# A change to a kernel

A Trainium2 kernel in raw Bass. Each change is traced through the code before it is run; then its result is given, and at the end why.

## The inputs

From the reference program:

~~~python
D_MODEL = 1024
BATCH = 1
SEQ = 256
DEPTH = 1
DA_HEADS = 8
DA_HEAD_DIM = 64
DA_V_DIM = 2 * DA_HEAD_DIM
DA_QK_W = DA_HEADS * 2 * DA_HEAD_DIM
DA_V_W = DA_HEADS * DA_V_DIM
Q_BLOCK = 128
DIL_PAIRS = ((128, 1), (512, 4), (2048, 16))
DIL_HEADS_PER_GROUP = 4
DIL_HEADS = DIL_HEADS_PER_GROUP * len(DIL_PAIRS)
DIL_HEAD_DIM = 64
DIL_W = DIL_HEADS * DIL_HEAD_DIM
DIL_OUT_W = DIL_HEADS_PER_GROUP * DIL_HEAD_DIM
N_BRANCH = 2
IN_COLS = 2 * DA_QK_W + DA_V_W + 3 * DIL_W + N_BRANCH * D_MODEL
ROPE_THETA = 500000.0
ROT_DIM = 16
D_FF = 2816
EPS = 1e-6
NEG = -1e30
N_META = 16
D_HY = 512
HY_GROUPS = 8
HY_SHORT = 3
HY_EMB = 33
HY_BANDS = (HY_EMB - 1) // 2
HY_FFN = 64
HY_TARGET = 1e-2
HY_DECAY_HI = 0.3
HY_DECAY_LO = 1.5
D_RG = 1024
RG_HEADS = 8
RG_HEAD_DIM = D_RG // RG_HEADS
RG_CONV = 4
RG_C = 8.0
PEER_HEADS = 8
N_KEYS = 128
N_EXPERTS = N_KEYS * N_KEYS
D_KEY = 256
D_HALF = D_KEY // 2
PEER_TOPK = 16
PEER_CHUNK = 16
D_IN = 3 * D_HY + 2 * D_RG + 2 * D_MODEL
def setup_inputs(seed=0):
    out = dict(first_inputs(seed))
    for name, value in second_inputs(seed + 1).items():
        if name != "x":
            out[name + "_2"] = value
    return out
def setup_inputs(seed=0):
    import zlib
    import numpy as np
    out = dict(_drawn_inputs(seed))
    spreads = {}
    factors = {'g_final_2': 8.287,
     'g_mix_2': 2.815,
     'b_gate_2': 7.675,
     'hy_conv_b_2': 2.895,
     'hy_b1_2': 2.889,
     'hy_freq_2': 8.0,
     'rg_gate_b_2': 27.47,
     'g_ffn_2': 30.728,
     'rg_conv_b_2': 6.03}
    for name, (base, spread) in spreads.items():
        noise = np.random.default_rng([zlib.crc32(name.encode()), seed]).standard_normal(out[name].shape)
        drawn = base * np.exp(spread * noise) if base else spread * noise
        out[name] = __import__('jax').numpy.asarray(drawn.astype(out[name].dtype))
    for name, factor in factors.items():
        out[name] = (out[name] * factor).astype(out[name].dtype)
    return out
~~~

## The kernel

This version passes the check below. Parts that the changes do not touch are left out, as marked.

~~~python
import math
from contextlib import ExitStack
import numpy as np
import concourse.bass as bass
from concourse import mybir
F32 = mybir.dt.float32
F32R = mybir.dt.float32r
I32 = mybir.dt.int32
U32 = mybir.dt.uint32
BF16 = mybir.dt.bfloat16
ALU = mybir.AluOpType
ACT = mybir.ActivationFunctionType
AX = mybir.AxisListType
P = 128
D = 1024
KT = D // P
T = 256
NM = 16
L = T + NM
FF = 2816
FT = FF // P
EPS = 1e-6
DA_H = 8
DH = 64
DIL = ((1, 64), (4, 64), (16, 64))
DIL_H = 4
# ... lines 27 to 31 left out
HYT = HY // P
HB = 16
FW = 64
RT = D // P
# ... lines 36 to 43 left out
NS = 6
NW = 3
EARLY = 4
CW = 1024
# ... lines 48 to 54 left out
START, N_CHUNKS = {}, 0
for _name, _n in STAGES:
    START[_name] = N_CHUNKS
    N_CHUNKS += _n
def _split_plan():
    by, hi, lo, before, slot = [], [], [], [], []
# ... lines 61 to 112 left out
def build(nc, x_d, meta_d, pos_d, stream_d, cols_d, w1_d, w2_d, w3_d, zt_d, decay_d, dft_d, idft_d, mask_d, sq_d, keys_d, out_d):
    with ExitStack() as ctx:
# ... lines 115 to 120 left out
        def sem(name):
            return ctx.enter_context(nc.semaphore(name))
# ... lines 123 to 125 left out
        sq = sb("sq", [P, KT, L])
        cols = sb("cols", [P, N_COLS])
        square = sb("square", [P, 3, P])
        ident, swap, ones = square[:, 0, :], square[:, 1, :], square[:, 2, :]
        stat = sb("stat", [P, 2, 32])
        rstd_out = sb("rstd_out", [P, L])
        root_t, rstd_t = stat[:, 0, 0:3], stat[:, 1, 0:3]
        sub_root_t, sub_rstd_t = stat[:, 0, 16:32], stat[:, 1, 16:32]
        small = sb("small", [P, 256])
# ... lines 135 to 140 left out
        ring_lo = over("ring_lo", "ring", 0, [P, NS, CW])
# ... lines 142 to 150 left out
        ps = ctx.enter_context(nc.psum_tensor("ps", [P, 8, 512], F32))
# ... lines 152 to 164 left out
        def col(name, n=0):
            at = COL[name] + n
            return cols[:, at:at + 1]
# ... lines 168 to 202 left out
        raw, rot = s.take(2, T), s.take(2, T)
        qk = s.take(28, T)
        va, vd = s.take(2, D), s.take(2, 3 * DIL_H * DH)
# ... lines 206 to 216 left out
        ffn_act = ffn_part[:, 0, :, :], ffn_part[:, 1, :, :]
# ... lines 218 to 260 left out
        assert s.at <= TOP_AT + 42 * NK
        gates_all = arena[:, :].rearrange("p (e t) -> p e t", t=T)
# ... lines 263 to 268 stand in the diff
        lo_pool, lo_dve = sem("lo_pool"), sem("lo_dve")
        h_hi, h_lo = sem("h_hi"), sem("h_lo")
# ... lines 271 to 273 left out
        loaded_cols, loaded_square, loaded_pos = sem("loaded_cols"), sem("loaded_square"), sem("loaded_pos")
# ... lines 275 to 278 left out
        sq_ready, sq_added = sem("sq_ready"), sem("sq_added")
        ssq_ready, std_ready = sem("ssq_ready"), sem("std_ready")
        rstd_ready, rstd_spread = sem("rstd_ready"), sem("rstd_spread")
# ... lines 282 to 287 stand in the diff
        flt_pe, flt_arg, flt_sin, flt_k = sem("flt_pe"), sem("flt_arg"), sem("flt_sin"), sem("flt_k")
        lam_prod, lam_sum, lam_exp = sem("lam_prod"), sem("lam_sum"), sem("lam_exp")
# ... lines 290 to 292 left out
        qk_ready = sem("qk_ready")
        va_copied, vd_copied, gate_copied = sem("va_copied"), sem("vd_copied"), sem("gate_copied")
# ... lines 295 to 315 left out
        tok_summed, tok_std, tok_rstd = sem("tok_summed"), sem("tok_std"), sem("tok_rstd")
# ... lines 317 to 319 left out
        def acc(n):
            return ps[:, n // 2, (n % 2) * T:(n % 2 + 1) * T]
# ... lines 322 to 327 left out
        def real(buf, k):
            return buf[:, k, NM:L]
        def ffn_up(base, j):
            return base + (1 if j == 0 else 3 * j)
        def ffn_down(base, j):
            return base + (3 * FT - 1 if j == FT - 1 else 3 * j + 4)
        def hi_part(c):
            if c >= START["experts"]:
                return peer_hi[:, SLOT[c], :]
            if SLOT[c] >= 2 * NW:
# ... lines 338 to 348 stand in the diff
            return ps[:, (1, 3)[n] if n < 2 else 4 + n % 2, :]
        def squares_at(n):
            return squared if n in (0, 2, 4) else sq
# ... lines 352 to 366 left out
            return sum(1 for n in range(N_EARLY, e) if joins(n))
        def joins(e):
# ... lines 369 to 374 stand in the diff
            return ps[:, 4 + 2 * t + b, j * P:(j + 1) * P]
        def quad_bank(q):
# ... lines 377 to 379 left out
        def _(sp):
            def part(n):
# ... lines 382 to 384 left out
            part(0)
            part(1)
# ... lines 387 to 391 left out
            sp.dma_start(square[:], sq_d).then_inc(loaded_square, 16)
# ... lines 393 to 409 left out
        def _(pool):
# ... lines 411 to 443 left out
            pool.wait_ge(x_ready, 8 * 4)
# ... lines 445 to 459 left out
        def _(act_e):
# ... lines 461 to 466 left out
            act_e.dma_start(cols[:], cols_d).then_inc(loaded_cols, 16)
# ... lines 468 to 474 stand in the diff
            def sqrt_table():
                A(spare, eps_full, ACT.Sqrt)
            def gained(n, name, half):
                for k in range(KT):
                    if k == 2:
                        root(n, T, half)
                    A(h[:, k, 0:T], acc(k), ACT.Copy, scale=col(name, k)).then_inc(gy_ready, 1)
# ... lines 482 to 496 stand in the diff
                    act_e.wait_ge(chunk_done, later(BEFORE[c] + 1, i, step))
                A(hi_part(c), ring[:, c % NS, :], ACT.Copy).then_inc(hi_ready, 1)
            todo = [0]
            def hi_to(c):
                for n in range(todo[0], c + 1):
                    if BY[n]:
                        hi(n)
                todo[0] = c + 1
            def input_hi(ready, w=T):
                for k in range(KT):
                    act_e.wait_ge(h_ready, ready + k + 1)
                    A(h_parts[0][:, k, L - w:L], h[:, k, L - w:L], ACT.Copy).then_inc(h_hi, 1)
# ... lines 509 to 511 left out
            for k in range(KT):
                if k % 2 == 0:
                    act_e.wait_ge(loaded_part[k // 2], 16)
                A(h_parts[0][:, k, NM:L], real(x, k), ACT.Copy, scale=col("g_pre_ffn1", k)).then_inc(h_hi, 1)
# ... lines 516 to 526 left out
            def ffn(f, base):
# ... lines 528 to 561 left out
                with act_e.Fori(0, (FT - plain) // 2) as i:
                    for m in (plain, plain + 1):
                        turn(m, i, 2)
                todo[0] = base + 3 * FT + 2
            ffn(0, START["ffn1"])
# ... lines 567 to 584 stand in the diff
                hi_to(START["qk"] + n + 5)
                between(n)
            hi_to(START["vd"] + 4)
            act_e.wait_ge(chunk_done, START["vd"])
            act_e.wait_ge(r_kept, 2)
# ... lines 590 to 595 stand in the diff
                    act_e.wait_ge(da_mixed, 2 * (hd - 1))
                for c in range(2):
                    for q in range(2):
                        A(da_p[:, hd % 2, 2 * c + q, :], ps[:, 2 * (hd % 2) + c, q * T:(q + 1) * T], ACT.Exp,
                          bias=small[:, 64 + 8 * (hd % 2) + 2 * c + q:65 + 8 * (hd % 2) + 2 * c + q], scale=DH ** -0.5,
                          accum_out=small[:, 80 + 8 * (hd % 2) + 2 * c + q:81 + 8 * (hd % 2) + 2 * c + q]).then_inc(da_exp, 1)
            da_exps(0)
            for hd in range(DA_H):
                if hd + 1 < DA_H:
                    da_exps(hd + 1)
                hi_to(START["gates"] + hd + 3)
# ... lines 607 to 609 left out
                A(da_at[:, hd % 2, :], ps[:, 6, :], ACT.Copy).then_inc(da_tcopied, 1)
            def dl_exps(j):
                act_e.wait_ge(dl_nbias, j + 1)
                o = 98 + 10 * (j % 2)
                for q in range(2):
                    A(dl_p[j % 2][:, :, q, :], dl_p[j % 2][:, :, q, :], ACT.Exp, bias=small[:, o + 2 + q:o + 3 + q], scale=DH ** -0.5,
                      accum_out=small[:, o + 6 + q:o + 7 + q]).then_inc(dl_exp, 1)
# ... lines 617 to 639 left out
            for hd in range(DA_H):
                act_e.wait_ge(oa_ready, hd + 1)
                A(oa_parts[:, 0, hd, :], oa[:, hd, :], ACT.Copy).then_inc(oa_hi, 1)
# ... lines 643 to 647 left out
            for n in range(KT):
                hi_to(START["proj_a"] + n + 3)
                act_e.wait_ge(merged_ready, n + 1)
                A(merged_parts[:, 0, n, :], mix_bank(n), ACT.Copy).then_inc(merged_hi, 1)
            for b in range(KT // 2):
                hi_to(START["out1"] + 2 * b + 4)
                if b == KT // 2 - 1:
                    hi_to(START["ffn2"] + 3)
                    sqrt_table()
                act_e.wait_ge(chunk_done, START["out1"] + 2 * b + 2)
                squared_in(3, 2 * b, acc(2 * b))
                squared_in(3, 2 * b + 1, acc(2 * b + 1))
            gained(3, "g_post_mix", False)
            for k in range(KT):
                act_e.wait_ge(x_ready, KT + k + 1)
                scaled_hi(4, k, "g_pre_ffn2")
            hi_to(START["ffn2"] + 4)
            root(4, T)
# ... lines 666 to 679 stand in the diff
            for n in range(RT):
                if n < EARLY:
                    act_e.wait_ge(early_scaled, n + 1)
                else:
                    act_e.wait_ge(chunk_done, START["rgx"] + n + 1)
                for d in range(2):
                    A(xc[d][:, n, :], in2_bank(n)[:, 0 if d == 0 else NM:L], ACT.Identity, scale=col("rg_conv_w_2", 4 * d * RT + n), bias=col("rg_conv_b_2", d * RT + n)).then_inc(rg_tap, 1)
                hi_to(START["rgx"] + n + 5)
            for n in range(12):
                part = (2, 1, 0)[n // 4] * HYT + n % 4
                act_e.wait_ge(chunk_done, START["hyena"] + n + 1)
                A(hu[:, n, :], in2_bank(RT + n)[:, 0:L], ACT.Identity, scale=col("hy_conv_w_2", 12 + part), bias=col("hy_conv_b_2", part)).then_inc(hy_tap, 1)
                hi_to(min(START["hyena"] + n + 5, START["rggate"] - 1))
            for d in range(2):
                for g in range(2):
                    for t in range(RT):
# ... lines 696 to 701 left out
                        A(r_g[d][:, t, :] if g == 0 else gate, gate, ACT.Sigmoid, bias=col("rg_gate_b_2", n)).then_inc(rg_sig, 1)
# ... lines 703 to 810 left out
            def expert(done, buf):
                act_e.wait_ge(chunk_done, done)
                A(ge_p[:, buf, :], ps[:, 4 + buf, 0:T], ACT.Gelu_apprx_tanh).then_inc(gelu_ready, 1)
            def tokens_out(t):
                act_e.wait_ge(xt_turned, t + 1)
                for b in range(2):
                    A(x_tok[:, t, b * 512:(b + 1) * 512], ps[:, 6 + b, :], ACT.Copy).then_inc(xt_ready, 1)
# ... lines 818 to 830 left out
            def out_of(t):
                for j in range(4):
                    if j == 0:
                        act_e.wait_ge(tok_turned, 2 * t + 1)
# ... lines 835 to 849 stand in the diff
        @block.vector
        def _(dve):
            steps = [0]
            V = nc.vector
            def link(ins):
                steps[0] += 1
# ... lines 856 to 873 stand in the diff
                for k in range(1, KT):
                    add_square(n, k, w)
                    after(k)
# ... lines 877 to 880 left out
            def norm_in(n, name, src, dst, w):
# ... lines 882 to 884 left out
                for k in range(KT):
                    V.scalar_tensor_tensor(dst(k), src(k), col(name, k), rstd(w), ALU.mult, ALU.mult).then_inc(h_ready, 1)
            def residual(n):
# ... lines 888 to 899 stand in the diff
            def scaled_lo(use, k, name):
                dve.wait_ge(h_hi, use * KT + k + 1)
                V.scalar_tensor_tensor(h_parts[1][:, k, NM:L], real(x, k), col(name, k), h_parts[0][:, k, NM:L].bitcast(F32), ALU.mult, ALU.subtract).then_inc(h_lo, 1)
# ... lines 903 to 910 left out
            def input_lo(use, w=T):
                for k in range(KT):
                    dve.wait_ge(h_hi, use * KT + k + 1)
                    V.tensor_tensor(h_parts[1][:, k, L - w:L], h[:, k, L - w:L], h_parts[0][:, k, L - w:L].bitcast(F32), ALU.subtract).then_inc(h_lo, 1)
            def lo(c, i=0, his=0, los=0):
                dve.wait_ge(hi_ready, later(HI[c], i, his))
                V.tensor_tensor(ring_lo[:, c % NS, :], ring[:, c % NS, :], hi_part(c).bitcast(F32), ALU.subtract).then_inc(lo_dve, 1)
# ... lines 918 to 950 left out
            def ffn(f, base):
                def one(n, done, buf):
# ... lines 953 to 959 left out
                    V.tensor_copy(ffn_act[0][:, buf, :], up).then_inc(act_hi, 1)
                    dve.wait_ge(act_hi, n)
                    V.tensor_tensor(ffn_act[1][:, buf, :], up, ffn_act[0][:, buf, :].bitcast(F32), ALU.subtract).then_inc(act_ready, 1)
# ... lines 963 to 968 left out
                if f == 0:
                    for n in (1, 2):
                        V.tensor_tensor(small[:, n - 1:n], col(f"lambda_q{n}"), col(f"lambda_k{n}"), ALU.mult).then_inc(lam_prod, 1)
                    V.scalar_tensor_tensor(small[:, 32:48], lam, -1.0, lam, ALU.mult, ALU.max).then_inc(lam_e, 1)
# ... lines 973 to 982 left out
                with dve.Fori(0, (FT - plain) // 2) as i:
# ... lines 984 to 991 stand in the diff
            keep_rstd(2)
# ... lines 993 to 995 left out
            def between(n):
# ... lines 997 to 1013 left out
                if n == 25:
                    dve.wait_ge(lam_exp, 2)
# ... lines 1016 to 1029 left out
                    V.tensor_scalar(small[:, 160:176], pl, RG_C, None, ALU.mult).then_inc(sp_ready, 1)
                    V.tensor_scalar(small[:, 176:192], pl, -RG_C, None, ALU.mult).then_inc(sp_ready, 1)
            for n in range(28):
                dve.wait_ge(chunk_done, START["qk"] + n + 1)
                straight = qk_bank(n)[:, 0:T]
                link(V.stream_shuffle(ps[:, 6 + n % 2, 0:T], straight, HALVES))
                link(V.tensor_tensor(straight, straight, rope_c, ALU.mult))
                link(V.tensor_tensor(rot[:, n % 2, :], ps[:, 6 + n % 2, 0:T], rope_s, ALU.mult))
# ... lines 1038 to 1047 stand in the diff
            def da_max(hd):
                dve.wait_ge(da_scores, hd + 1)
                o = 8 * (hd % 2)
                link(V.tensor_reduce(small[:, 48 + o:52 + o], ps[:, 2 * (hd % 2):2 * (hd % 2) + 2, :].rearrange("p c (q k) -> p c q k", q=2), AX.X, ALU.max, negate=True))
                V.tensor_scalar(small[:, 64 + o:68 + o], small[:, 48 + o:52 + o], DH ** -0.5, None, ALU.mult).then_inc(da_nbias, 1)
            def da_mix(hd):
                dve.wait_ge(da_exp, 4 * (hd + 1))
                o = 80 + 8 * (hd % 2)
                link(V.reciprocal(small[:, o:o + 4], small[:, o:o + 4]))
                link(V.tensor_scalar(small[:, o + 2:o + 4], small[:, o + 2:o + 4], small[:, 7:8], None, ALU.mult))
                if hd >= 2:
                    dve.wait_ge(da_turned, hd - 1)
                for q in range(2):
                    link(V.tensor_scalar(da_t[:, q, :], da_p[:, hd % 2, 2 + q, :], small[:, o + 2 + q:o + 3 + q], None, ALU.mult))
                    V.scalar_tensor_tensor(da_a[:, hd % 2, q, :], da_p[:, hd % 2, q, :], small[:, o + q:o + q + 1], da_t[:, q, :], ALU.mult, ALU.add).then_inc(da_mixed, 1)
# ... lines 1063 to 1127 left out
            for n in range(KT):
                link(V.tensor_tensor(merged[:, n, :], acc(n), sg[:, 8 + n, :], ALU.mult))
# ... lines 1130 to 1136 left out
            add_squares(3)
            residual(3)
            add_squares(4, lambda k: scaled_lo(2, k - 3, "g_pre_ffn2") if k >= 3 else None)
            for k in range(KT - 3, KT):
                scaled_lo(2, k, "g_pre_ffn2")
# ... lines 1142 to 1149 stand in the diff
                    inverse(6, L)
                early_low(0, k, early_rgx, x[:, k, :], NORMS[6])
            norm_in(6, NORMS[6], lambda k: x[:, k, :], lambda k: h[:, k, :], L)
            def scale_early(n):
                dve.wait_ge(chunk_done, START["rgx"] + n + 1)
# ... lines 1155 to 1158 left out
            for n in range(RT):
# ... lines 1160 to 1162 left out
                src = in2_bank(n)
                for j in range(1, 4):
                    if j > 1:
                        dve.wait_ge(dve_step, steps[0] - 1)
                    V.scalar_tensor_tensor(xc[0][:, n, j:L], src[:, 0:L - j], col("rg_conv_w_2", j * RT + n), xc[0][:, n, j:L], ALU.mult, ALU.add).then_inc(dve_step, 1)
# ... lines 1168 to 1176 left out
            for n in range(12):
                dve.wait_ge(hy_tap, n + 1)
                src = in2_bank(RT + n)
                part = (2, 1, 0)[n // 4] * HYT + n % 4
# ... lines 1181 to 1434 left out
            def expert(tile, n, buf, part):
                dve.wait_ge(gelu_ready, n)
                V.tensor_tensor(act_p[:, buf, :], ge_p[:, buf, :], tile, ALU.mult).then_inc(act_gated, 1)
                dve.wait_ge(act_gated, n + (2 * FT - NA))
                V.tensor_copy(peer_part[0][:, part, :], act_p[:, buf, :]).then_inc(act_hi, 1)
                dve.wait_ge(act_hi, n + 2 * FT)
                V.tensor_tensor(peer_part[1][:, part, :], act_p[:, buf, :], peer_part[0][:, part, :].bitcast(F32), ALU.subtract).then_inc(peer_act, 1)
# ... lines 1442 to 1452 left out
            def add_tokens(t):
                if t == 0:
                    dve.wait_ge(xt_ready, 4)
                    dve.wait_ge(y_done, 7)
                else:
                    dve.wait_ge(chunk_done, N_CHUNKS)
                for b in range(2):
# ... lines 1460 to 1468 stand in the diff
            def out_of(t):
                dve.wait_ge(tok_turned, 2 * t + 2)
                for j in range(4):
                    V.tensor_scalar(h[:, 4 + j, NM + t * P:NM + (t + 1) * P], turned_back(t, 1, j), col(NORMS[8], 4 + j), None, ALU.mult).then_inc(out_dve, 1)
# ... lines 1473 to 1479 left out
        def _(pe):
            M = nc.tensor.matmul
            def land(c):
                pe.wait_ge(landed[c % NS], 16 * (c // NS + 1))
# ... lines 1484 to 1490 left out
            def product(out, c, cols_at, parts, start, stop):
                w_hi, w_lo = hi_part(c)[:, cols_at:cols_at + P], ring_lo[:, c % NS, cols_at:cols_at + P]
                M(out, w_hi, parts[0], start=start, stop=False, skip_group_check=True)
                M(out, w_hi, parts[1], start=False, stop=False, skip_group_check=True)
                return M(out, w_lo, parts[0], start=False, stop=stop, skip_group_check=True)
            def tile(c, out, parts, ready=None, beside=None):
                low(c)
                for k in range(KT):
                    if ready:
                        pe.wait_ge(ready[0], ready[1] + k + 1)
                    ins = product(out, c, k * P, parts(k), k == 0, k == KT - 1)
# ... lines 1502 to 1506 left out
            def h_real(k):
# ... lines 1508 to 1510 left out
            def spread(out, column, tn):
# ... lines 1512 to 1524 stand in the diff
            def warm_up(n):
                for _ in range(n):
                    M(ps[:, 6, T:T + P], ident, ident, start=True, stop=True)
            def opening(first, outs, begins, parts, hi_sem, lo_sem, seen, n=None, late=(0, 0, 0, 0), w=T, sum_at=None, spread_at=None):
                for step in range(KT + max(late)):
                    if step < KT:
                        pe.wait_ge(hi_sem, seen + step + 1)
                    for m, out in enumerate(outs):
                        c, k = first + m, step - late[m]
                        if not 0 <= k < KT:
                            continue
                        if k == 0:
                            low(c)
                        M(out, hi_part(c)[:, k * P:(k + 1) * P], parts(k)[0], start=(k == 0 and begins[m]), stop=False, skip_group_check=True)
                        M(out, ring_lo[:, c % NS, k * P:(k + 1) * P], parts(k)[0], start=False, stop=False, skip_group_check=True)
                    if step == sum_at:
                        sum_of(n, w)
                    if step == spread_at:
                        spread_rstd(n, w)
                if n is not None and sum_at is None:
                    sum_of(n, w)
                for pair in range(0, len(outs), 2):
                    for k in range(KT):
                        pe.wait_ge(lo_sem, seen + k + 1)
                        for m in (pair, pair + 1):
                            ins = M(outs[m], hi_part(first + m)[:, k * P:(k + 1) * P], parts(k)[1], start=False, stop=(k == KT - 1), skip_group_check=True)
                            if k == KT - 1:
                                ins.then_inc(chunk_done, 1)
                    if n is not None and pair == 0 and spread_at is None:
                        spread_rstd(n, w)
# ... lines 1555 to 1557 left out
            def ffn(f, base):
                def half(j, buf, part, i=0, step=0, beside=None):
                    c = ffn_up(base, j) - 1 + part
                    low(c, i, step)
                    for k in range(KT):
                        if j == 0 and part == 0:
                            pe.wait_ge(h_lo, k + 1)
# ... lines 1565 to 1568 left out
                def norm_beside(k):
                    if k == 1:
                        pe.wait_ge(loaded_square, 16)
                        sum_of(0)
                    if k == 6:
                        spread_rstd(0)
                def first(j, buf, i=0, step=0):
                    half(j, buf, 0, i, step)
                    half(j, buf, 1, i, step)
# ... lines 1578 to 1590 stand in the diff
                    pe.wait_ge(act_ready, i * 2 + (f * FT + m) if step else f * FT + m)
                    second(m - 1, (m - 1) % 2, False, False, i, step)
# ... lines 1593 to 1597 left out
                else:
                    opening(base, [ps[:, 4 + m // 2, m % 2 * T:(m % 2 + 1) * T] for m in range(4)], (True, False, True, False), h_real, h_hi, h_lo, 2 * KT, 4)
                pe.wait_ge(act_ready, f * FT + 1)
                second(0, 0, True, False)
                plain = 2
                if f == 0:
# ... lines 1604 to 1607 left out
                    M(ps[0:FW, 7, 0:L], w1[0:2 * HB + 1, :], zt[0:2 * HB + 1, :], start=True, stop=True).then_inc(flt_pe, 1)
# ... lines 1609 to 1611 left out
                    M(ps[0:FW, 7, 0:L], w2[0:FW, :], hdn[0:FW, :], start=True, stop=True).then_inc(flt_pe, 1)
# ... lines 1613 to 1615 left out
                with pe.Fori(0, (FT - plain) // 2) as i:
                    for m in (plain, plain + 1):
# ... lines 1618 to 1626 stand in the diff
                    pe.wait_ge(qk_ready, 6)
                if n in (8, 11, 14):
# ... lines 1629 to 1634 left out
                    for d in range(2):
                        ins = M(ps[0:tn, 1 + d, :], hdn[0:FW + 1, t0:t0 + tn], w3[0:FW + 1, d * HY:(d + 1) * HY], start=True, stop=True)
                    ins.then_inc(flt_pe, 1)
                if n in (17, 20, 23):
                    m = (n - 17) // 3
                    f0, fn = LT[m]
                    pe.wait_ge(flt_k, 6 + 2 * m)
                    for d, src in ((0, ksum), (1, kdif)):
# ... lines 1643 to 1657 stand in the diff
                    turned = m + 1
            pe.wait_ge(flt_k, 12)
            pe.wait_ge(qk_ready, 26)
            for name, width, b0 in (("va", D, 0), ("vd", 3 * DIL_H * DH, 4)):
                if b0:
                    pe.wait_ge(qk_ready, 28)
# ... lines 1664 to 1685 left out
                ins = tile(START["gates"] + n, gate_bank(n), h_real, None, beside)
# ... lines 1687 to 1789 left out
            opening(START["out1"], [acc(0), acc(1)], (True, False), merged_of, merged_hi, merged_lo, 0)
            for n in range(2, KT):
                tile(START["out1"] + n, acc(n), merged_of).then_inc(chunk_done, 1)
            sum_of(3)
# ... lines 1794 to 1801 stand in the diff
                if n >= 6:
                    pe.wait_ge(rg_conv, n - 5)
                tile(START["rgx"] + n, in2_bank(n)[:, 0:L], h_all, (h_lo, 3 * KT) if n == EARLY else None).then_inc(chunk_done, 1)
# ... lines 1805 to 1810 left out
            for d in range(2):
                w = L if d == 0 else T
                for g in range(2):
                    c = START["rggate"] + 2 * d + g
                    land(c)
                    for t in range(RT):
# ... lines 1817 to 1823 left out
                        M(side_bank(n)[:, 0:w], ring[:, c % NS, t * P:(t + 1) * P], xc[d][:, t, :], start=True, stop=True).then_inc(rg_gated if t < RT - 1 else chunk_done, 1)
# ... lines 1825 to 1913 left out
            def second(e, begin=False, end=False, i=0, step=0, los=0):
# ... lines 1915 to 1917 left out
                for t in range(2):
                    a_hi, a_lo = (part[:, e % 3, t * P:(t + 1) * P] for part in peer_part)
                    for b in range(2):
                        w_hi, w_lo = (part[:, b * 512:(b + 1) * 512] for part in (hi_part(c), ring_lo[:, c % NS, :]))
# ... lines 1922 to 1991 left out
def _stream(i):
# ... lines 1993 to 2002 left out
    qa, ka, va, qd, kd, vd, ga, gb = (w[:, a:b] for a, b in zip(cuts[:-1], cuts[1:]))
# ... lines 2004 to 2046 left out
def _constants():
# ... lines 2048 to 2070 left out
    sq = np.stack([np.eye(P, dtype=f32), swap, np.ones((P, P), f32)], 1)
# ... lines 2072 to 2096 left out
~~~

## The check

Each version is built for the chip and then run in the instruction-level simulator with its race detector on. The run must end, and the outputs must be finite and agree with the reference within bounds. A version can fail by a data race, a semaphore race, a deadlock, NaN or inf, wrong values, a read of memory that it has not written, or a refusal by the build. The simulator fills memory that was never written with NaN and refuses most reads of bytes that still belong to an earlier tile. The race detector takes semaphore waits and drains, with what follows from them, as order. Queue order serves between TensorE's matmuls and transposes, except in the row-tile case below; on another engine it does not order a compute instruction's write after an earlier compute instruction's read, whatever the distance. It also counts as data races, when nothing orders them, two engines on one PSUM bank and 32-partition quadrant, reads included; two matmuls from different row tiles of one tiling mode into one bank and quadrant; and two Pool instructions in which different Q7 cores both read or both write the same 16 partitions, the cores being counted from each operand's start partition. A wait on an engine's compute instruction covers its earlier compute instructions. Most reads of SBUF or PSUM bytes last written under another tensor's name are refused, padding included.

## Change 1, to the kernel above

~~~diff
--- before.py
+++ after.py
@@ -263,6 +263,10 @@
         x_tok = arena[:, 0:2 * D].rearrange("p (a d) -> p a d", a=2)
         sq_tok = sq.rearrange("p k l -> p (k l)")[:, 0:D]
         sum_t, part_t = small[:, 244:247], small[:, 247:248]
+        sums_of = small[:, 192:198].rearrange("p (a b) -> p a b", a=2)
+        y_tok = h.rearrange("p k l -> p (k l)")[:, 0:2 * D].rearrange("p (a d) -> p a d", a=2)
+        squares_tok = sq.rearrange("p k l -> p (k l)")[:, 0:4 * 512].rearrange("p (a d) -> p a d", a=4)
+        root_of = raw[:, :, 0:P]
         landed = [sem(f"landed{i}") for i in range(NS)]
         chunk_done = sem("chunk_done")
         hi_ready = sem("hi_ready")
@@ -282,6 +286,8 @@
         sub_rstd, sub_spread = sem("sub_rstd"), sem("sub_spread")
         early_hi, early_lo, early_scaled = sem("early_hi"), sem("early_lo"), sem("early_scaled")
         h_ready, x_ready = sem("h_ready"), sem("x_ready")
+        y_kept, y_kept_last, diag_ready, y_turned = sem("y_kept"), sem("y_kept_last"), sem("diag_ready"), sem("y_turned")
+        half_summed, part_ready = sem("half_summed"), sem("part_ready")
         y_done, gy_ready, r_kept, scaled, eps_set = sem("y_done"), sem("gy_ready"), sem("r_kept"), sem("scaled"), sem("eps_set")
         warm_set = sem("warm_set")
         loaded_part = [sem(f"loaded_part{n}") for n in range(KT // 2)]
@@ -338,11 +344,11 @@
                 return low_hi[:, SLOT[c] - 2 * NW, :]
             return main_hi[:, SLOT[c], :] if SLOT[c] < NW else more_hi[:, SLOT[c] - NW, :]
         def qk_bank(n):
-            return ps[:, (4, 5, 0, 1, 2, 3)[n] if n < 6 else (4, 5, 0, 3)[(n - 6) % 4], :]
+            return ps[:, (4, 5, 2, 3, 0, 1)[n] if n < 6 else (4, 5, 3, 0)[(n - 6) % 4], :]
         def mix_bank(n):
             return ps[:, 4 + n % 4, 0:T]
         def in2_bank(n):
-            return ps[:, (4, 5, 0, 1, 2, 3)[n % 6], :]
+            return ps[:, (4, 5, 2, 3, 0, 1)[n % 6], :]
         def side_bank(n):
             return ps[:, (6, 7, 4, 5)[n % 4], :]
         def wq_bank(n):
@@ -369,6 +375,10 @@
             return min(q for q in range(QUADS + 1) if up_to(q) > e)
         def late_bank(e):
             return ps[:, 2 + e % 2 if e < NA - AFTER else 4 + e % 2, :]
+        def sums_before(n):
+            return (0, 2, 3, 4, 6, 7).index(n)
+        def turned_x(k):
+            return ps[:, (6, 7, 0, 1)[k // 2], (k % 2) * T:(k % 2 + 1) * T]
         def by_token(t, b):
             return ps[:, 2 * t + b, :]
         def turned_back(t, b, j):
@@ -468,7 +478,7 @@
             def squared_in(n, k, src, w=T):
                 A(squares_at(n)[:, k, 0:w] if k else running(n, w), src, ACT.Square).then_inc(sq_ready, 1)
             def root(n, w, half=False):
-                act_e.wait_ge(ssq_ready, n + 1)
+                act_e.wait_ge(ssq_ready, sums_before(n) + 1)
                 for p, c in token_tiles(w):
                     ins = A(root_t[0:p, c], ps[0:p, 6, c], ACT.Sqrt, scale=(4.0 if half else 1.0) / D, bias=(eps_half if half else eps_full)[0:p, :])
                 ins.then_inc(std_ready, 1)
@@ -482,15 +492,19 @@
             def scaled_hi(n, k, name):
                 A(h_parts[0][:, k, NM:L], real(x, k), ACT.Copy, scale=col(name, k)).then_inc(h_hi, 1)
                 squared_in(n, k, real(x, k))
-            def down_squares(n, f, base):
-                for b in range(KT // 2):
-                    if b < KT // 2 - 1:
-                        act_e.wait_ge(y_done, 3 * f + b + 1)
-                    else:
-                        hi_to(base + 3 * FT + 3)
-                        act_e.wait_ge(chunk_done, base + 3 * FT)
-                    squared_in(n, 2 * b, acc(2 * b))
-                    squared_in(n, 2 * b + 1, acc(2 * b + 1))
+            def token_roots(f, base):
+                def summed(n, src, into):
+                    A(squares_tok[:, n, :], src, ACT.Square, accum_out=into).then_inc(tok_summed, 1)
+                    if n:
+                        act_e.wait_ge(tok_summed, 3 * f + n + 1)
+                        act_e.wait_ge(part_ready, 2 * f + n)
+                        A(root_t[:, n - 1:n], into, ACT.Sqrt, scale=4.0 / D, bias=sums_of[:, n - 1, 2:3]).then_inc(tok_std, 1)
+                for b in range(2):
+                    act_e.wait_ge(y_kept, 3 * f + b + 1)
+                    summed(b, y_tok[:, 0, b * 512:(b + 1) * 512], sums_of[:, 0, b:b + 1])
+                act_e.wait_ge(chunk_done, base + 3 * FT)
+                summed(2, by_token(1, 1), sums_of[:, 1, 1:2])
+                A(y_tok[:, 1, 512:1024], by_token(1, 1), ACT.Copy).then_inc(y_kept_last, 1)
             def hi(c, i=0, step=0):
                 act_e.wait_ge(landed[c % NS], later(16 * (c // NS + 1), i, step // NS * 16))
                 if BEFORE[c] is not None:
@@ -567,18 +581,18 @@
             act_e.dma_start(mask, mask_d).then_inc(loaded_mask, 16)
             sqrt_table()
             hi_to(START["qk"] + 2)
-            down_squares(1, 0, START["ffn1"])
-            gained(1, "g_post_ffn1", True)
-            hi_to(START["qk"] + 4)
+            token_roots(0, START["ffn1"])
+            hi_to(START["qk"] + 3)
             for k in range(KT):
                 act_e.wait_ge(x_ready, k + 1)
                 scaled_hi(2, k, "g_pre_mix")
+            hi_to(START["qk"] + 4)
             root(2, T)
             hi_to(START["qk"] + 5)
             def between(n):
                 if n == 0:
                     act_e.wait_ge(lam_sum, 1)
-                    A(small[:, 4:6], ps[:, 3, 0:2], ACT.Exp).then_inc(lam_exp, 1)
+                    A(small[:, 4:6], ps[:, 1, 0:2], ACT.Exp).then_inc(lam_exp, 1)
                     act_e.wait_ge(lam_e, 1)
                     A(small[:, 16:32], small[:, 32:48], ACT.Exp, scale=-1.0).then_inc(lam_exp, 1)
             for n in range(28):
@@ -590,6 +604,10 @@
             for b in range(4):
                 A(va[:, b // 2, (b % 2) * 512:(b % 2 + 1) * 512], ps[:, b, :], ACT.Copy, scale=rstd_t[:, b // 2:b // 2 + 1]).then_inc(va_copied, 1)
             hi_to(START["gates"] + 2)
+            act_e.wait_ge(chunk_done, START["gates"])
+            for b in range(4):
+                c0, cn = (b % 2) * 512, (512, 256)[b % 2]
+                A(vd[:, b // 2, c0:c0 + cn], ps[:, 4 + b, 0:cn], ACT.Copy, scale=rstd_t[:, b // 2:b // 2 + 1]).then_inc(vd_copied, 1)
             def da_exps(hd):
                 act_e.wait_ge(da_nbias, hd + 1)
                 if hd >= 2:
@@ -666,14 +684,14 @@
             ffn(1, START["ffn2"])
             sqrt_table()
             hi_to(START["rgx"] + 2)
-            down_squares(5, 1, START["ffn2"])
-            gained(5, "g_post_ffn2", True)
-            hi_to(START["rgx"] + 4)
+            token_roots(1, START["ffn2"])
+            hi_to(START["rgx"] + 3)
             act_e.wait_ge(loaded_small, 16 * N_SMALL)
             for k in range(KT):
                 act_e.wait_ge(x_ready, 2 * KT + k + 1)
                 A(early_rgx[0][:, k, :], x[:, k, :], ACT.Copy, scale=col(NORMS[6], k)).then_inc(early_hi, 1)
                 squared_in(6, k, x[:, k, :], L)
+            hi_to(START["rgx"] + 4)
             root(6, L)
             hi_to(START["rgx"] + 5)
             input_hi(0, L)
@@ -835,15 +853,15 @@
                     A(h[:, j, NM + t * P:NM + (t + 1) * P], turned_back(t, 0, j), ACT.Copy, scale=col(NORMS[8], j)).then_inc(out_act, 1)
             act_e.wait_ge(xt_added, 2)
             A(sq_tok, x_tok[:, 0, :], ACT.Square, accum_out=sum_t[:, 0:1]).then_inc(tok_summed, 1)
-            act_e.wait_ge(tok_summed, 1)
+            act_e.wait_ge(tok_summed, 7)
             A(root_t[:, 0:1], sum_t[:, 0:1], ACT.Sqrt, scale=1.0 / D, bias=eps_full).then_inc(tok_std, 1)
             act_e.wait_ge(xt_added, 3)
             A(sq_tok[:, 0:512], x_tok[:, 1, 0:512], ACT.Square, accum_out=sum_t[:, 1:2]).then_inc(tok_summed, 1)
-            act_e.wait_ge(tok_summed, 2)
+            act_e.wait_ge(tok_summed, 8)
             A(part_t, sum_t[:, 1:2], ACT.Identity, scale=1.0 / D, bias=eps_full).then_inc(tok_summed, 1)
             act_e.wait_ge(xt_added, 4)
             A(sq_tok[:, 512:1024], x_tok[:, 1, 512:1024], ACT.Square, accum_out=sum_t[:, 2:3]).then_inc(tok_summed, 1)
-            act_e.wait_ge(tok_summed, 4)
+            act_e.wait_ge(tok_summed, 10)
             A(root_t[:, 1:2], sum_t[:, 2:3], ACT.Sqrt, scale=1.0 / D, bias=part_t).then_inc(tok_std, 1)
             out_of(0)
             out_of(1)
@@ -856,18 +874,18 @@
                 ins.then_inc(dve_step, 1)
                 dve.wait_ge(dve_step, steps[0])
             def inverse(n, w):
-                dve.wait_ge(std_ready, n + 1)
+                dve.wait_ge(std_ready, sums_before(n) + 1)
                 for p, c in token_tiles(w):
                     ins = V.reciprocal(rstd_t[0:p, c], root_t[0:p, c])
                 ins.then_inc(rstd_ready, 1)
             def inverse_root(n, w):
                 if n != 6:
                     inverse(n, w)
-                dve.wait_ge(rstd_spread, n + 1)
+                dve.wait_ge(rstd_spread, sums_before(n) + 1)
             def add_square(n, k, w=T):
-                dve.wait_ge(sq_ready, KT * n + k + 1)
+                dve.wait_ge(sq_ready, KT * sums_before(n) + k + 1)
                 if k > 1:
-                    dve.wait_ge(sq_added, (KT - 1) * n + k - 1)
+                    dve.wait_ge(sq_added, (KT - 1) * sums_before(n) + k - 1)
                 total = running(n, w)
                 V.tensor_tensor(total if k < KT - 1 else squares_at(n)[:, 0, 0:w], total, squares_at(n)[:, k, 0:w], ALU.add).then_inc(sq_added, 1)
             def add_squares(n, after=lambda k: None, w=T):
@@ -888,12 +906,32 @@
                 inverse_root(n, T)
                 for k in range(KT + 1):
                     if k < KT:
-                        dve.wait_ge(gy_ready, n // 2 * KT + (k | 1) + 1)
+                        dve.wait_ge(gy_ready, (k | 1) + 1)
                         V.tensor_tensor(acc(k), h[:, k, 0:T], rstd(T), ALU.mult).then_inc(dve_step, 1)
                         steps[0] += 1
                     if k:
                         dve.wait_ge(dve_step, steps[0] - (k < KT))
                         V.tensor_tensor(real(x, k - 1), real(x, k - 1), acc(k - 1), ALU.add).then_inc(x_ready, 1)
+            def root_diagonal(f, t):
+                dve.wait_ge(tok_std, 2 * f + t + 1)
+                V.reciprocal(rstd_t[:, t:t + 1], root_t[:, t:t + 1]).then_inc(tok_rstd, 1)
+                dve.wait_ge(tok_rstd, 2 * f + t + 1)
+                V.tensor_scalar(root_of[:, t, :], ident, rstd_t[:, t:t + 1], None, ALU.mult).then_inc(diag_ready, 1)
+            def residual_by_token(f, base, name):
+                for n, (t, b) in enumerate(((0, 0), (0, 1), (1, 0))):
+                    dve.wait_ge(y_done, 3 * f + n + 1)
+                    V.tensor_copy(y_tok[:, t, b * 512:(b + 1) * 512], by_token(t, b)).then_inc(y_kept, 1)
+                dve.wait_ge(tok_summed, 3 * f + 1)
+                V.tensor_scalar(sums_of[:, 0, 2:3], sums_of[:, 0, 0:1], 4.0 / D, 4.0 * EPS, ALU.mult, ALU.add).then_inc(part_ready, 1)
+                dve.wait_ge(y_kept, 3 * f + 3)
+                V.scalar_tensor_tensor(squares_tok[:, 3, :], by_token(1, 0), 1.0, y_tok[:, 1, 0:512], ALU.mult, ALU.mult, accum_out=sums_of[:, 1, 0:1]).then_inc(half_summed, 1)
+                dve.wait_ge(half_summed, f + 1)
+                V.tensor_scalar(sums_of[:, 1, 2:3], sums_of[:, 1, 0:1], 4.0 / D, 4.0 * EPS, ALU.mult, ALU.add).then_inc(part_ready, 1)
+                root_diagonal(f, 0)
+                root_diagonal(f, 1)
+                for k in range(KT):
+                    dve.wait_ge(y_turned, KT * f + k + 1)
+                    V.scalar_tensor_tensor(real(x, k), turned_x(k), col(name, k), real(x, k), ALU.mult, ALU.add).then_inc(x_ready, 1)
             def early_low(seen, k, parts, src, name):
                 dve.wait_ge(early_hi, seen + k + 1)
                 V.scalar_tensor_tensor(parts[1][:, k, :], src, col(name, k), parts[0][:, k, :].bitcast(F32), ALU.mult, ALU.subtract).then_inc(early_lo, 1)
@@ -984,8 +1022,8 @@
                     for m in (plain, plain + 1):
                         turn_of(m, i, 2)
             ffn(0, START["ffn1"])
-            add_squares(1)
-            residual(1)
+            dve.wait_ge(loaded_square, 16)
+            residual_by_token(0, START["ffn1"], "g_post_ffn1")
             add_squares(2, lambda k: scaled_lo(1, k - 3, "g_pre_mix") if k >= 3 else None)
             for k in range(KT - 3, KT):
                 scaled_lo(1, k, "g_pre_mix")
@@ -1038,10 +1076,6 @@
                 V.tensor_tensor(qk[:, n, :], rot[:, n % 2, :], straight, ALU.add).then_inc(qk_ready, 1)
                 dve.wait_ge(qk_ready, n + 1)
                 between(n)
-            dve.wait_ge(chunk_done, START["gates"])
-            for b in range(4):
-                c0, cn = (b % 2) * 512, (512, 256)[b % 2]
-                V.tensor_scalar(vd[:, b // 2, c0:c0 + cn], ps[:, 4 + b, 0:cn], rstd_t[:, b // 2:b // 2 + 1], None, ALU.mult).then_inc(vd_copied, 1)
             def gate_scale(n):
                 dve.wait_ge(chunk_done, START["gates"] + n + 1)
                 V.tensor_tensor(sg[:, n, :], gate_bank(n), rstd_out[:, 0:T], ALU.mult).then_inc(gate_copied, 1)
@@ -1142,8 +1176,7 @@
             lo(START["ffn2"] + 4)
             keep_rstd(4)
             ffn(1, START["ffn2"])
-            add_squares(5)
-            residual(5)
+            residual_by_token(1, START["ffn2"], "g_post_ffn2")
             add_squares(6, w=L)
             for k in range(KT):
                 if k == KT // 2:
@@ -1460,9 +1493,9 @@
                     piece = x_tok[:, t, b * 512:(b + 1) * 512]
                     V.tensor_tensor(piece, piece, by_token(t, b), ALU.add).then_inc(xt_added, 1)
             def scale_tokens(t):
-                dve.wait_ge(tok_std, t + 1)
+                dve.wait_ge(tok_std, 4 + t + 1)
                 V.reciprocal(rstd_t[:, t:t + 1], root_t[:, t:t + 1]).then_inc(tok_rstd, 1)
-                dve.wait_ge(tok_rstd, t + 1)
+                dve.wait_ge(tok_rstd, 4 + t + 1)
                 for b in range(2):
                     piece = x_tok[:, t, b * 512:(b + 1) * 512]
                     V.tensor_scalar(piece, piece, rstd_t[:, t:t + 1], None, ALU.mult).then_inc(tok_scaled, 1)
@@ -1512,13 +1545,13 @@
                 return M(out, column.to_broadcast([tn, P]), ident[0:tn, 0:tn], start=True, stop=True)
             def sum_of(n, w=T):
                 if n:
-                    pe.wait_ge(std_ready, n)
-                pe.wait_ge(sq_added, (KT - 1) * (n + 1))
+                    pe.wait_ge(std_ready, sums_before(n))
+                pe.wait_ge(sq_added, (KT - 1) * (sums_before(n) + 1))
                 for t, (t0, tn) in enumerate(LT[0:2] if w == T else LT):
                     ins = M(ps[0:tn, 6, t:t + 1], squares_at(n)[:, 0, t0:t0 + tn], ones[:, 0:1], start=(t == 0), stop=True, skip_group_check=True)
                 ins.then_inc(ssq_ready, 1)
             def spread_rstd(n, w=T):
-                pe.wait_ge(rstd_ready, n + 1)
+                pe.wait_ge(rstd_ready, sums_before(n) + 1)
                 for t, (t0, tn) in enumerate(LT[0:2] if w == T else LT):
                     ins = spread(ps[:, 7, t0:t0 + tn], rstd_t[0:tn, t:t + 1], tn)
                 ins.then_inc(rstd_spread, 1)
@@ -1578,13 +1611,16 @@
                 def second(j, buf, begin, end, i=0, step=0):
                     c = ffn_down(base, j)
                     low(c, i, step)
-                    for t in range(KT):
-                        ins = product(acc(t), c, t * P, (ffn_act[0][:, buf, :], ffn_act[1][:, buf, :]), begin and t % 2 == 0, end)
-                        if end and t % 2 and t < KT - 1:
-                            ins.then_inc(y_done, 1)
+                    for t in range(2):
+                        a_hi, a_lo = (part[:, buf, t * P:(t + 1) * P] for part in ffn_act)
+                        for b in range(2):
+                            w_hi, w_lo = (part[:, b * 512:(b + 1) * 512] for part in (hi_part(c), ring_lo[:, c % NS, :]))
+                            M(by_token(t, b), a_hi, w_hi, start=begin, stop=False)
+                            M(by_token(t, b), a_hi, w_lo, start=False, stop=False)
+                            ins = M(by_token(t, b), a_lo, w_hi, start=False, stop=end)
+                            if end and t + b < 2:
+                                ins.then_inc(y_done, 1)
                     ins.then_inc(chunk_done, 1)
-                    if end:
-                        sum_of(4 * f + 1)
                 def turn(m, i=0, step=0):
                     pe.wait_ge(act_ready, i * 2 + (f * FT + m - 1) if step else f * FT + m - 1)
                     first(m, m % 2, i, 2 * step)
@@ -1618,9 +1654,18 @@
                         turn(m, i, 2)
                 pe.wait_ge(act_ready, f * FT + FT)
                 second(FT - 1, (FT - 1) % 2, False, True)
+            def turn_back(f):
+                for t in range(2):
+                    pe.wait_ge(y_kept, 3 * f + 2 + t)
+                    pe.wait_ge(diag_ready, 2 * f + t + 1)
+                    for k in range(KT):
+                        if t and k == KT // 2:
+                            pe.wait_ge(y_kept_last, f + 1)
+                        ins = M(turned_x(k)[:, t * P:(t + 1) * P], y_tok[:, t, k * P:(k + 1) * P], root_of[:, t, :], start=True, stop=True)
+                        if t:
+                            ins.then_inc(y_turned, 1)
             ffn(0, START["ffn1"])
-            spread_rstd(1)
-            warm_up(6)
+            turn_back(0)
             def between(n):
                 if n == 8:
                     pe.wait_ge(iota_ready, 1)
@@ -1643,15 +1688,15 @@
                         for k, (t0, tn) in enumerate(LT):
                             ins = M(ps[0:fn, 1 + d, :], dft[0:tn, k, d, f0:f0 + fn], src[0:tn, k, :], start=(k == 0), stop=(k == 2))
                     ins.then_inc(flt_pe, 1)
-            opening(START["qk"], [qk_bank(m)[:, 0:T] for m in range(4)], (True,) * 4, h_real, h_hi, h_lo, KT, 2, (0, 0, 2, 4))
+            opening(START["qk"], [qk_bank(m)[:, 0:T] for m in range(4)], (True,) * 4, h_real, h_hi, h_lo, KT, 2, (0, 0, 0, 2))
             pe.wait_ge(lam_prod, 2)
-            M(ps[:, 3, 0:2], ones, small[:, 0:2], start=True, stop=True).then_inc(lam_sum, 1)
+            M(ps[:, 1, 0:2], ones, small[:, 0:2], start=True, stop=True).then_inc(lam_sum, 1)
             turned = 0
             for n in range(4, 28):
                 if n == 5:
                     pe.wait_ge(lam_exp, 1)
                 elif n > 5:
-                    pe.wait_ge(qk_ready, n - 5 if n < 9 else n - 3)
+                    pe.wait_ge(qk_ready, n - 5 if n < 8 else n - 4 if n == 8 else n - 3)
                 tile(START["qk"] + n, qk_bank(n)[:, 0:T], h_real).then_inc(chunk_done, 1)
                 for m in range(turned, min(turned + 2, n)):
                     between(m + 1)
@@ -1794,8 +1839,7 @@
             spread_rstd(3)
             warm_up(6)
             ffn(1, START["ffn2"])
-            spread_rstd(5)
-            warm_up(6)
+            turn_back(1)
             opening(START["rgx"], [in2_bank(m)[:, 0:L] for m in range(4)], (True,) * 4, lambda k: (early_rgx[0][:, k, :], early_rgx[1][:, k, :]),
                     early_hi, early_lo, 0, 6, (0, 0, KT, KT), L, KT + 1, KT + 6)
             for n in range(4, RT):
~~~

### Trace

1. Hunks in order.
- New views: `sums_of` = small 192..197, `y_tok` over `h`, `squares_tok` over `sq`, `root_of` over `raw`.
- New semaphores: `y_kept`, `y_kept_last`, `diag_ready`, `y_turned`, `half_summed`, `part_ready`.
- `qk_bank` and `in2_bank` reordered to 4,5,2,3,0,1; the qk cycle from n=6 becomes 4,5,3,0.
- `sums_before` renumbers the norm sums; `turned_x(k)` uses banks 6,7,0,1, two k per bank.
- ACT: `down_squares` and `gained` give way to `token_roots`; the lambda Exp reads bank 1; the vd copies move from DVE to ACT; `tok_summed` waits become 7, 8, 10.
- DVE: `residual(1)` and `residual(5)` become `residual_by_token`; `tok_std`/`tok_rstd` waits rise by 4.
- PE: FFN `second` writes `by_token`, `turn_back` is new, `late` tuple and qk waits change, `spread_rstd(1)`/`(5)` and their `warm_up`s go.

2. Renumbering. Uses 0,2,3,4,6,7 map to 0..5. For n=2, `sum_of` waits `std_ready` 1 and `sq_added` 14; `add_square` waits `sq_ready` 8+k+1; `root` waits `ssq_ready` 2; `inverse` waits `std_ready` 2. Sum 0 gave 8 squares, 7 adds and one root. For n=6 the index is 4: four earlier sums, 32 squares. No printed call keeps 1 or 5. `residual` now waits `(k | 1) + 1` on `gy_ready`, and only `gained(3, ...)` feeds it, so 2..8 is reachable.

3. Down projection on PE. `M(by_token(t, b), a_hi, w_hi, start=begin, ...)`: the output is [128 tokens, 512 channels], one full 2 KiB bank each, banks 0..3. The stationary is 128 columns and the moving operand 512, which is legal. j=0 starts, j=21 stops. `t + b < 2` at the end gives three `y_done` increments: (0,0), (0,1), (1,0); `chunk_done` follows (1,1). Can a DVE copy meet a matmul in its bank? Each (t,b) has its own bank and increments on its last matmul, so the copies of banks 0, 1, 2 are ordered.

4. Token statistics, f=0. DVE waits `y_done` 1,2,3 and copies; `y_kept` reaches 3. ACT waits `y_kept` 1 and squares half 0 into `sums_of[:, 0, 0:1]`, `tok_summed` 1. DVE waits that and forms `4/D*sum + 4*EPS`, `part_ready` 1. ACT squares half 1, waits `tok_summed` 2 and `part_ready` 1, then takes Sqrt with that bias: twice the rms, as the half residual needs. For t=1, DVE multiplies PSUM bank 2 by the SBUF copy (only one PSUM input), `half_summed` 1, `part_ready` 2. ACT waits `chunk_done` for bank 3, then `tok_summed` 3 and `part_ready` 2. Can this cycle? DVE needs `tok_summed` 1, which ACT gives without any part; no cycle. After f=1 the counts are 6 and 4, so final waits 7, 8, 10 and `4 + t + 1` agree (the `part_t` Identity supplies 9).

5. `turn_back` arithmetic. lhsT is `y_tok` [tokens, 128 channels], rhs is diag(rstd) [tokens, tokens]; the output is [channels, tokens] scaled by token, which is what `real(x, k)` takes with `col(name, k)`. t=0 waits `y_kept` 3f+2, so banks 0 and 1 have been copied out before they are overwritten; t=1 waits 3f+3, and k=4 waits `y_kept_last`. Sources are written first.

6. Do the reads of the turned result keep off a bank PE still writes? PE, t=1: `ins = M(turned_x(k)[:, t * P:(t + 1) * P], ...)` with `ins.then_inc(y_turned, 1)` for every k. DVE: `dve.wait_ge(y_turned, KT * f + k + 1)`, then it reads `turned_x(k)`.
- k=0, f=0: DVE waits 1. `turned_x(0)` is `ps[:, 6, 0:256]`. `turned_x(1)` is `ps[:, 6, 256:512]`, the same bank. PE's next matmul, k=1 t=1, writes bank 6 columns 384..511 on all 128 partitions. Its waits are `y_kept` 3 and `diag_ready` 2, both satisfied before k=0; neither follows the DVE read.
- k=2 and 3 share bank 7 in the same way; k=4 and 5 share bank 0; k=6 and 7 bank 1.
Does the other side order them? The DVE wait at k=0 covers only matmul k=0, not k=1. No link exists in either direction. "PSUM — Partial Sum Buffer" in the Trainium skill says a TensorE write and a VectorE read of one bank and quadrant collide even at disjoint columns, so guarding must be per bank. The kernel's own `residual` waits `(k | 1) + 1`, exactly the pair of one bank; here the `| 1` is absent.

7. Could timing hide it? PE goes from k=0 straight to k=1 in the stream, while DVE starts once k=0 has completed. The k=1 write falls around the start of the read, and no increment separates them in any case.

8. Remaining places. qk reuse: n=8 takes bank 3, last used by n=3, and waits `qk_ready` 4; n=9 takes bank 0, used by n=4, waits 6; n=7 takes bank 5, used by n=1, waits 2. These suffice. Lambda: bank 1 is written after opening's `h_lo` waits, behind the DVE reads of `turned_x(6)` and `(7)`; n=5 waits `lam_exp` 1. `late` (0,0,0,2) touches banks 2 and 3: bank 2's DVE square precedes `part_ready` 2, and bank 3's ACT copy precedes `y_kept_last`; both precede the x updates behind `h_hi`.

9. vd on ACT: it waits `chunk_done` gates and reads banks 4..7 with `rstd_t`, after `r_kept` 2. The waits of later gate tiles are left out, as are other users of small 192..197 and of `raw`'s arena bytes during FFN 2.

10. Weighing: counts, shapes and scaling hold on the printed lines, and no deadlock shows. The certain fault, met first at the end of FFN 1, is the VectorE read of bank 6 for k=0 against the TensorE write for k=1, unordered. Forecast: the race detector reports a PSUM bank conflict.

Verdict before the run: it fails with a data race (chance of passing: 5 in 100).

### Result

The version failed with a data race.

~~~text
PsumBankConflict: PSUM bank conflict (core 0): DVE READ(ps) and the earlier PE WRITE(ps) both use PSUM bank 6, partitions 0-31, and nothing orders them: the earlier instruction is PE instruction #1349 and engine DVE is only synchronized with PE instructions through #1348.
Prior Instruction I-7351 :  PE Matmult out=[dt.float32@ps_set+3456:[[4096, 128], [1, 128]]] in=[dt.float32@arena_set+2560:[[32768, 128], [1, 128]], dt.float32@h_set+1152:[[2176, 128], [1, 128]]] start_tensor_calc=True stop_tensor_calc=True tile_size=(128, 128) tile_position=(0, 0)  update:S[y_turned]++1
Current Instruction I-3200 : DVE TensorScalarPtr wait:S[y_turned]>=1 out=[dt.float32@x_set+16:[[2176, 128], [1, 256]]] in=[dt.float32@ps_set+3072:[[4096, 128], [1, 256]], dt.float32@cols_set+8:[[279, 128], [1, 1]], dt.float32@x_set+16:[[2176, 128], [1, 256]]] op0=AluOpType.mult reverse0=False op1=AluOpType.add reverse1=False apply_transpose=False is_tensor_scalar_addr=False is_scalar_tensor_tensor=True is_tensor_tensor_scan=False negate_second_output=False  update:S[x_ready]++1
~~~

## Trying a fix

Step 6 found this fault. The message's DVE read, waiting `y_turned` >= 1, covers PE only through #1348; PE #1349 is the k=1 matmul into bank 6 at column 384, beside the k=0 read. The wait in `residual_by_token` must cover both matmuls of a bank.

~~~diff
--- before.py
+++ after.py
@@ -931,5 +931,5 @@
                 root_diagonal(f, 1)
                 for k in range(KT):
-                    dve.wait_ge(y_turned, KT * f + k + 1)
+                    dve.wait_ge(y_turned, KT * f + (k | 1) + 1)
                     V.scalar_tensor_tensor(real(x, k), turned_x(k), col(name, k), real(x, k), ALU.mult, ALU.add).then_inc(x_ready, 1)
             def early_low(seen, k, parts, src, name):
~~~

The DVE now waits for 2, 4, 6 and 8 turned tiles per FFN, so the last matmul into each of banks 6, 7, 0 and 1 precedes every read there. The largest count, 16, is reached, and PE waits for nothing from these reads inside `turn_back`, so no deadlock arises. The risk is a second fault in left-out lines, such as other users of `raw`, `small` or the reordered banks. Chance of passing: 77 in 100.

The patched version passed the check.

The pass confirms the cause. It leaves left-out users of `raw` and `small` accepted only by the simulator; the patched version was not run on a chip. The patch cures the fault: each read in `residual_by_token` follows both t=1 matmuls of its bank. It gives up the overlap of an even k's update with the next matmul. A PE wait on `x_ready` before each odd k's t=1 matmul would be another place.

## Why change 1 failed

The deciding rule is that two engines on one bank and quadrant need an order, even at disjoint columns. The check's description and the Trainium skill's PSUM page give it. Before the change, `residual` waited for `rstd_spread`, which `spread_rstd` gives after the last down product, so no down product into banks 0 to 3, where `residual` wrote `acc(k)`, was still open.

A chip would be exposed too: the PSUM page says a collision ends with status 1004 and that colliding readers mostly get wrong data. Whether this pair overlaps in time there was not run.

The trace in hindsight. The forecast was right, and step 6 decided it. Recounting bears out steps 3 to 6. Step 7 is a guess about timing, but the finding does not need it. Step 9 left the later gate tiles and other users of `small` and `raw` open on left-out lines. The failing run stops before settling that; the patched version keeps those lines, so the simulator accepts them. Step 8 gives a false reason for bank 3: the ACT copy need not precede the x updates for k=0 to 3, since the matmuls for those k do not wait for `y_kept_last`. Its conclusion holds because that copy stands before `scaled_hi` in ACT's queue, so it precedes every `h_hi` increment that the opening waits for. Steps 3 to 5 rest on printed waits, which the patched version also keeps, along with the bank map of `turned_x`. The trace named no second fault, and the run of the patched version showed none.

To carry over. When matmul outputs that share a PSUM bank and quadrant are handed to VectorE or ScalarE one at a time, check that each read waits for the last of those matmuls, or that the next matmul into that bank and quadrant waits for the read; disjoint columns do not help.
